# A change to a kernel

A Trainium2 kernel in raw Bass for eight cores. Each change is traced through the code before it is run; then its result is given, and at the end why.

## The inputs

From the reference program:

~~~python
D_MODEL = 1024
BATCH = 8
SEQ = 2048
DEPTH = 1
D_MIX = D_MODEL
CONV_DIM = D_MIX // 2
CONV_KSIZE = 3
SB_HEADS = 8
SB_HEAD_DIM = 64
SB_DIM = SB_HEADS * SB_HEAD_DIM
Q_BLOCK = 128
D_FF = 4 * D_MODEL
N_MOD = 6
EPS = 1e-6
IN_SPLITS = (CONV_DIM, 2 * CONV_DIM, 3 * CONV_DIM,
             3 * CONV_DIM + SB_DIM, 3 * CONV_DIM + 2 * SB_DIM)
D_IN = 3 * CONV_DIM + 3 * SB_DIM
def setup_inputs(seed: int = 0) -> dict:
    key = jax.random.key(seed)
    ks = jax.random.split(key, 20)
    f32 = jnp.float32
    nrm = lambda k, shape, s: jax.random.normal(k, shape, f32) * s
    return {
        "x": nrm(ks[0], (BATCH, SEQ, D_MODEL), 1.0),
        "c": nrm(ks[1], (BATCH, D_MODEL), 1.0),
        "w_ada": nrm(ks[2], (D_MODEL, N_MOD * D_MODEL), D_MODEL ** -0.5),
        "b_ada": nrm(ks[3], (N_MOD * D_MODEL,), 0.01),
        "norm1_g": 1.0 + nrm(ks[4], (D_MODEL,), 0.02),
        "w_in": nrm(ks[5], (D_MODEL, D_IN), D_MODEL ** -0.5),
        "conv_w": nrm(ks[6], (CONV_KSIZE, CONV_DIM), CONV_KSIZE ** -0.5),
        "q_norm_g": 1.0 + nrm(ks[7], (SB_HEAD_DIM,), 0.02),
        "k_norm_g": 1.0 + nrm(ks[8], (SB_HEAD_DIM,), 0.02),
        "conv_out_g": 1.0 + nrm(ks[9], (CONV_DIM,), 0.02),
        "attn_out_g": 1.0 + nrm(ks[10], (SB_DIM,), 0.02),
        "w_out": nrm(ks[11], (D_MIX, D_MODEL), D_MIX ** -0.5),
        "norm2_g": 1.0 + nrm(ks[12], (D_MODEL,), 0.02),
        "w_ff1": nrm(ks[13], (D_MODEL, D_FF), D_MODEL ** -0.5),
        "w_ff2": nrm(ks[14], (D_FF, D_MODEL), D_FF ** -0.5),
    }
~~~

## The kernel

This version passes the check below. Parts that the changes do not touch are left out, as marked.

~~~python
import numpy as np
import ml_dtypes
import concourse.bass as bass
import concourse.mybir as mybir
from contextlib import ExitStack
from concourse.bass_utils import run_bass_kernel_spmd
F32 = mybir.dt.float32
BF16 = mybir.dt.bfloat16
AF = mybir.ActivationFunctionType
ALU = mybir.AluOpType
S = 2048
D = 1024
DIN = 3072
DFF = 4096
NTT = 4
EPS = 1e-6
KB = 1024
NV = 96
V_C, V_BADA, V_G1, V_G2, V_CONV, V_GQ, V_GK, V_GMIX = 0, 8, 56, 64, 72, 84, 85, 86
C_ID, C_TRI, C_COMP, C_BLK, C_ONES, C_NEGM = 0, 128, 256, 384, 512, 640
SM_MODT = 0
SM_A1, SM_S1, SM_A2, SM_S2 = 48, 56, 64, 72
SM_SC32 = 80
SM_SS1, SM_RS1, SM_SS2, SM_RS2 = 88, 104, 120, 136
SM_SSM, SM_RSM = 152, 184
SM_HALO = 216
SM_C64, SM_EPS = 250, 251
UNITS = []
# ... lines 29 to 32 left out
NU = len(UNITS)
COMPS = [sum(1 for u in UNITS[:n] if u[2] > 0) for n in range(NU + 1)]
def qlo_of(n):
    i, c, kb = UNITS[n]
    return max(0, kb - 4 * i) * 128
FSTEPS = [(0, 0), (1, 0), (2, 0), (3, 0)] + [(q, t) for q in (3, 0, 1, 2) for t in (1, 2, 3)]
COST = {"T": 1.2, "Q": 4, "QB": 1.5, "V": 4, "C": 4, "SC": 1, "SA": 1, "A": 8, "B": 4, "O": 4, "N": 1.2, "F1": 4, "F2": 4, "W": 5, "NS": 2, "NN": 2}
GROUPS = ("T", "Q", "QB", "V", "C", "SC", "SA", "A", "B", "O", "N", "F1", "F2")
RATES = (9.8, 9.6, 9.2, 9.0)
PB_PRE = (0, 1, 2, 3, 4, 5, 6, 7)
PB_MID = (5, 6, 7)
def conv_tasks(t):
    return [("C", t, j, p, h) for j in range(4) for p in range(3) for h in range(2)]
def qv_tasks(t):
    out = []
    for m in range(4):
        out += [("Q", t, m, 0), ("Q", t, m, 1), ("V", t, m, 0), ("V", t, m, 1), ("Q", t, 4 + m, 0), ("Q", t, 4 + m, 1)]
    return out
def norm1_tasks(t):
    return [("X", t, 0), ("X", t, 1)] + [("T", t, kc) for kc in range(8)]
def mix(a, b):
    a = [a[i:i + 2] for i in range(0, len(a), 2)]
    b = [b[i:i + 2] for i in range(0, len(b), 2)]
    pos = [((i + 0.5) / len(a), 0, x) for i, x in enumerate(a)] + [((i + 0.5) / len(b), 1, x) for i, x in enumerate(b)]
    pos.sort(key=lambda e: e[:2])
    return [x for e in pos for x in e[2]]
def out_tasks(t):
    return [("O", t, tbi, fh, p) for tbi in range(4) for fh in range(2) for p in range(2)]
def norm2_tasks(t):
    return [("NN", t, b) for b in range(4)] + [("N", t, kc) for kc in range(8)]
def f1_tasks(s):
    return [("F1", s, ffc, h) for ffc in range(8) for h in range(2)]
def f2_tasks(s):
    return [("F2", s, tbi, fh, h) for tbi in range(4) for fh in range(2) for h in range(2)]
# ... lines 67 to 119 left out
def plan():
    sched, placed, later = [], {}, {}
    def place(task, step):
        sched[step].append(task)
        assert task not in placed
        placed[task] = step
        for f, lag in follow(task):
            later.setdefault(step + lag, []).append(f)
    def ready(task, step):
        return all(p in placed and placed[p] + lag <= step for p, lag in needs(task))
    def run(queue, step, quota, mid=False):
# ... lines 131 to 165 left out
    step = 0
# ... lines 167 to 181 left out
    for n, (i, c, kb) in enumerate(UNITS):
        if kb == 0:
            sa[first + n + 6] = ("SA", i, c)
    for n in range(NU + 6):
        s = first + n
        w = (512 - qlo_of(n)) / 512 if n < NU else 0.5
        if s in sa:
            later.setdefault(s, []).append(sa[s])
        credit = min(credit + RATES[UNITS[min(n, NU - 1)][0]] * (0.35 + w) / 1.2, 14)
        if xq and ready(xq[0], s):
            q.insert(0, xq.pop(0))
        if bs and n >= 6 and ready(bs[0], s):
            q.insert(0, bs.pop(0))
        credit -= run(q, s, credit, True)
    step = first + NU + 6
    mid_end = step
    q += [("RS", 1), ("RS", 2), ("RS", 3)]
# ... lines 199 to 215 left out
SCHED, FIRST, MID_END, PLACED = plan()
NSTEP = len(SCHED)
def on_act(task):
    k = task[0]
    if k == "T":
        return task[1] == 0 and task[2] % 2 == 0
    if k == "N":
        return task[1] > 0 and task[2] % 2 == 0
    if k == "F1":
        return task[1] >= 4
    return k == "QB"
def count():
# ... lines 228 to 233 left out
    for step in range(NSTEP):
        for task in SCHED[step]:
# ... lines 236 to 239 left out
            if g not in bank:
                if step < FIRST:
                    cand = [b for b in PB_PRE if b not in held]
                elif step < MID_END:
# ... lines 244 to 266 left out
    for step in range(NSTEP + 1):
# ... lines 268 to 312 left out
FILL, AEV, VEV, BANK, FREE = count()
LASTP = max(FILL[g] for g in FILL if PLACED.get(g, PLACED.get(g + (1,), 0)) < FIRST)
def build(nc):
    di = lambda n, s, d: nc.dram_tensor(n, s, d, kind="ExternalInput").ap()
# ... lines 317 to 325 left out
    out_d = nc.dram_tensor("out", [S, D], F32, kind="ExternalOutput").ap()
    es = ExitStack()
    sb = lambda n, s, d: es.enter_context(nc.sbuf_tensor(n, s, d))
    sem = lambda n: es.enter_context(nc.semaphore(n))
    AR = sb("arena", [128, 202 * KB // 2], BF16)
# ... lines 331 to 335 left out
    PS = [es.enter_context(nc.psum_tensor("ps%d" % i, [128, 1024], F32)) for i in range(4)]
    def bank(b):
        return PS[b // 2][:, (b % 2) * 512:(b % 2) * 512 + 512]
    def bank_bf(b):
        return PS[b // 2][:, (b % 2) * 512:(b % 2) * 512 + 256].bitcast(BF16)
    def pair(k):
        return PS[k][:].rearrange("p (a b) -> p a b", b=512)
    def view(off, shape, dt):
        n = 1
        for d_ in shape[1:]:
            n *= d_
        a = AR[:, off // 2:(off + n * (4 if dt == F32 else 2)) // 2]
        if dt == F32:
            a = a.bitcast(F32)
        if len(shape) == 3:
            a = a.rearrange("p (a b) -> p a b", b=shape[2])
        return a
    sm = lambda o, n=1: small[:, o:o + n]
    ident = cbf[:, C_ID:C_ID + 128]
    TRI = cbf[:, C_TRI:C_TRI + 128]
    COMP = cbf[:, C_COMP:C_COMP + 128]
    BLK = cbf[:, C_BLK:C_BLK + 128]
    ONES = cbf[:, C_ONES:C_ONES + 128]
    NEGM = cbf[:, C_NEGM:C_NEGM + 128]
# ... lines 360 to 363 left out
    ya = view(56 * KB, [128, 4, S], BF16)
    u_v = [view((72 + 4 * i) * KB, [128, 2, 512], F32) for i in range(3)]
    sp_v = [view((84 + 2 * i) * KB, [128, 2, 512], BF16) for i in range(2)]
    a_v = [view((88 + 2 * i) * KB, [128, 2, 512], BF16) for i in range(2)]
    r_v = view(92 * KB, [128, 2, 512], F32)
    xs0 = [view((72 + 4 * i) * KB, [128, D], F32) for i in range(4)]
    wqkv = view(96 * KB, [128, 8, 1536], BF16)
# ... lines 371 to 387 left out
    RING_OFF = [120, 128, 136, 152, 40, 48, 56, 64]
# ... lines 389 to 398 left out
    def x1(t, tbi):
        return x1_0[tbi // 2][:, tbi % 2, :] if t == 0 else x1_t[t][:, tbi, :]
    ZP, BP, OB = pair(0), pair(1), 4
# ... lines 402 to 411 left out
    p_fill, a_ev, v_ev = [sem(n) for n in ("p_fill", "a_ev", "v_ev")]
    p_z, a_u, a_sp, p_b, a_r, p_comp, v_a, p_o, v_ya, v_yasq = [sem(n) for n in (
        "p_z", "a_u", "a_sp", "p_b", "a_r", "p_comp", "v_a", "p_o", "v_ya", "v_yasq")]
    block = es.enter_context(nc.Block())
    last_of = lambda kinds, ts: max(v for g, v in FILL.items() if g[0] in kinds and g[1] in ts)
    QBS = sorted((g for g in FILL if g[0] == "QB"), key=lambda g: FILL[g])
    QIDX = {g[1:]: n for n, g in enumerate(QBS)}
    SAS = sorted((g for g in FILL if g[0] == "SA"), key=lambda g: FILL[g])
    SCS = sorted((g for g in FILL if g[0] == "SC"), key=lambda g: FILL[g])
# ... lines 421 to 423 left out
    def ring_of(s):
        if s < 4:
            return 0, s + 1
        return {3: (0, 4), 0: (4, 1), 1: (0, 5), 2: (4, 2)}[FSTEPS[s][0]]
    @block.sync
    def _(sp):
# ... lines 430 to 452 left out
        for t in range(1, 4):
            if t == 1:
                sp.wait_ge(p_z, NU)
            if t == 2:
                sp.wait_ge(p_o, NU)
            if t == 3:
                sp.wait_ge(v_a, NU)
            sp.dma_start(out=x1_t[t], in_=x_d[t * 512:(t + 1) * 512, :].rearrange("(b p) n -> p b n", p=128)).then_inc(ld_x1[t], 16)
        for t in range(4):
# ... lines 462 to 467 left out
        def ada_load(ci, h):
            pool.dma_start(out=wa[h], in_=wada_d[512 * h:512 * h + 512, ci * 512:(ci + 1) * 512].rearrange("(kc p) n -> p kc n", p=128)).then_inc(ld_wa[h], 16)
        def w1_load(q, h, slot):
            pool.dma_start(out=ring[slot], in_=wff1_d[512 * h:512 * h + 512, q * 1024:(q + 1) * 1024].rearrange("(kc p) n -> p kc n", p=128)).then_inc(ld_ring[slot], 16)
        def w2_load(q, h, slot):
            pool.dma_start(out=ring[slot], in_=wff2_d[q * 1024 + 512 * h:q * 1024 + 512 * h + 512, :].rearrange("(kc p) n -> p kc n", p=128)).then_inc(ld_ring[slot], 16)
# ... lines 474 to 509 left out
    def _(pe):
        def bank_free(g):
            p = FREE[g]
            if p is None:
                return
            if p[0] == "QB" or p[0] in ("T", "N", "F1") and on_act(p):
                pe.wait_ge(a_ev, AEV[p])
            elif p[0] == "Q":
                pe.wait_ge(v_ev, VEV[("QB",) + p[1:]])
            else:
                after = {"F2": 1, "F1": 1}.get(p[0], 0)
                if p[0] == "C":
                    after = (0, 4, 1)[p[3]]
                pe.wait_ge(v_ev, VEV[p] - after)
        def h_ready(t):
            pe.wait_ge(v_ev, VEV[("T", t, 7)])
            if t == 0:
                pe.wait_ge(a_ev, AEV[("T", 0, 6)])
        def fill(task):
            k = task[0]
            if k == "T":
                t, kc = task[1:]
                if kc == 0:
                    pe.wait_ge(v_ev, VEV[("XN", t, 1)])
                if kc == 0 and t == 0:
                    pe.wait_ge(ld_cbf, 16)
                bank_free(task)
                for tbi in range(4):
                    last = pe.transpose(bank_bf(BANK[task])[:, tbi * 128:(tbi + 1) * 128], xn[:, tbi, kc * 128:(kc + 1) * 128], ident)
                last.then_inc(p_fill, 1)
            if k == "Q":
                t, it, h = task[1:]
                g = task[:-1]
                if h == 0:
                    bank_free(g)
                    h_ready(t)
                    if t == 0:
                        pe.wait_ge(ld_wqkv, 16)
                for kc in range(4 * h, 4 * h + 4):
                    last = pe.matmul(bank(BANK[g]), lhsT=wqkv[:, kc, it * 128:it * 128 + 128], rhs=hT[t % 2][:, kc, :], start=kc == 0, stop=kc == 7)
                if h == 1:
                    last.then_inc(p_fill, 1)
            if k == "QB":
                t, it = task[1:]
                bank_free(task)
                pe.wait_ge(a_ev, AEV[("Q", t, it)])
                n = QIDX[(t, it)]
                pe.matmul(bank(BANK[task]), lhsT=BLK, rhs=sq[n % 2 if t == 0 else 0], start=True, stop=True).then_inc(p_fill, 1)
            if k == "V":
                t, tbi, h = task[1:]
                g = task[:-1]
                if h == 0:
                    bank_free(g)
                    h_ready(t)
                    if t == 0:
                        pe.wait_ge(ld_wqkv, 16)
                for kc in range(4 * h, 4 * h + 4):
                    last = pe.matmul(bank(BANK[g]), lhsT=hT[t % 2][:, kc, tbi * 128:(tbi + 1) * 128], rhs=wqkv[:, kc, 1024:1536], start=kc == 0, stop=kc == 7)
                if h == 1:
                    last.then_inc(p_fill, 1)
            if k == "C":
                t, j, p, h = task[1:]
                g = task[:-1]
                f = (1, 2, 0)[p]
                if h == 0:
                    bank_free(g)
                    h_ready(t)
                    if t == 0:
                        pe.wait_ge(ld_wcon, 16)
                for kc in range(4 * h, 4 * h + 4):
                    last = pe.matmul(bank(BANK[g]), lhsT=wcon[:, kc, f * 512 + j * 128:f * 512 + (j + 1) * 128], rhs=hT[t % 2][:, kc, :], start=kc == 0, stop=kc == 7)
                if h == 1:
                    last.then_inc(p_fill, 1)
            if k == "SC":
                t, j = task[1:]
                bank_free(task)
                pe.wait_ge(v_ev, VEV[("C", t, j, 2)])
                for tbi in range(4):
                    last = pe.matmul(bank(BANK[task])[:, tbi:tbi + 1], lhsT=ysq[:, tbi * 128:(tbi + 1) * 128], rhs=ONES[:, 0:1], start=True, stop=True)
                last.then_inc(p_fill, 1)
            if k == "SA":
                t, c = task[1:]
                bank_free(task)
                pe.wait_ge(v_yasq, 4 * t + c + 1)
                for tbi in range(4):
                    last = pe.matmul(bank(BANK[task])[:, tbi:tbi + 1], lhsT=yasq[:, tbi * 128:(tbi + 1) * 128], rhs=ONES[:, 0:1], start=True, stop=True)
                last.then_inc(p_fill, 1)
            if k == "A":
                ci = task[1]
                bank_free(task)
                pe.wait_ge(v_scb, 9)
                pe.wait_ge(ld_wa0[ci // 2], 16)
                b, col = bank(BANK[task]), ci % 2 * 512
                for jj in range(4):
                    for kc in range(8):
                        last = pe.matmul(b[:, jj:jj + 1], lhsT=wa0[ci // 2][:, kc, col + jj * 128:col + (jj + 1) * 128], rhs=scbf[:, kc:kc + 1], start=kc == 0, stop=kc == 7)
                last.then_inc(p_fill, 1)
            if k == "B":
                ci, h = task[1:]
                bank_free(task)
                pe.wait_ge(ld_wa[h], 16 * (ci - 3))
                b = bank(BANK[task])
                if ci // 2 in (2, 5):
                    for kc in range(4):
                        last = pe.matmul(b, lhsT=scb[:, 4 * h + kc, :], rhs=wa[h][:, kc, :], start=kc == 0, stop=kc == 3)
                else:
                    for jj in range(4):
                        for kc in range(4):
                            last = pe.matmul(b[:, jj:jj + 1], lhsT=wa[h][:, kc, jj * 128:(jj + 1) * 128], rhs=scbf[:, 4 * h + kc:4 * h + kc + 1], start=kc == 0, stop=kc == 3)
                last.then_inc(p_fill, 1)
            if k == "O":
                t, tbi, fh, p = task[1:]
                bank_free(task)
                if (tbi, fh, p) == (0, 0, 0):
                    pe.wait_ge(v_ev, VEV[("W", 7)])
                src = (yc, ya)[p]
                for j in range(4):
                    last = pe.matmul(bank(BANK[task]), lhsT=src[:, j, t * 512 + tbi * 128:t * 512 + (tbi + 1) * 128], rhs=wog[:, 4 * p + j, fh * 512:(fh + 1) * 512], start=j == 0, stop=j == 3)
                last.then_inc(p_fill, 1)
            if k == "N":
                t, kc = task[1:]
                if kc == 0:
                    pe.wait_ge(v_ev, VEV[("NN", t, 3)])
                bank_free(task)
                for tbi in range(4):
                    last = pe.transpose(bank_bf(BANK[task])[:, tbi * 128:(tbi + 1) * 128], xn2[:, tbi, kc * 128:(kc + 1) * 128], ident)
                last.then_inc(p_fill, 1)
            if k == "F1":
                s, ffc, h = task[1:]
                q, t = FSTEPS[s]
                g = task[:-1]
                base, loads = ring_of(s)
                if h == 0:
                    bank_free(g)
                    if ffc == 0:
                        pe.wait_ge(ld_ring[base], 16 * loads)
                        pe.wait_ge(ld_ring[base + 1], 16 * loads)
                        pe.wait_ge(v_ev, VEV[("N", t, 7)])
                        if t:
                            pe.wait_ge(a_ev, AEV[("N", t, 6)])
                for kc in range(4 * h, 4 * h + 4):
                    last = pe.matmul(bank(BANK[g]), lhsT=ring[base + h][:, kc % 4, ffc * 128:(ffc + 1) * 128], rhs=h2T[t][:, kc, :], start=kc == 0, stop=kc == 7)
                if h == 1:
                    last.then_inc(p_fill, 1)
            if k == "F2":
                s, tbi, fh, h = task[1:]
                g = task[:-1]
                base, loads = ring_of(s)
                if h == 0:
                    bank_free(g)
                    if (tbi, fh) == (0, 0):
                        pe.wait_ge(ld_ring[base + 2], 16 * loads)
                        pe.wait_ge(ld_ring[base + 3], 16 * loads)
                        pe.wait_ge(v_ev, VEV[("F1", s, 7)])
                for ffc in range(4 * h, 4 * h + 4):
                    last = pe.matmul(bank(BANK[g]), lhsT=gT[s % 2][:, ffc, tbi * 128:(tbi + 1) * 128], rhs=ring[base + 2 + h][:, ffc % 4, fh * 512:(fh + 1) * 512], start=ffc == 0, stop=ffc == 7)
                if h == 1:
                    last.then_inc(p_fill, 1)
        def scores(n):
            i, c, kb = UNITS[n]
            qlo = qlo_of(n)
            diag = kb >= 4 * i
            if n:
                pe.wait_ge(a_u, n)
            if n == 0:
                pe.wait_ge(v_ev, max(VEV[g] for g in VEV if g in FILL and FILL[g] <= LASTP))
                pe.wait_ge(a_ev, max(AEV[g] for g in AEV if g in FILL and FILL[g] <= LASTP))
            if kb == 4 * i + 3:
                pe.wait_ge(v_ev, max(VEV[("QB", i, c)], VEV[("QB", i, 4 + c)]))
            for h in range(2):
                last = pe.matmul(ZP[:, h, qlo:512], lhsT=k_v[64 * h:64 * h + 64, c, kb * 128:(kb + 1) * 128], rhs=q_v[i % 2][64 * h:64 * h + 64, c, qlo:512],
                                 start=True, stop=not diag, tile_position=(64 * h, 0), skip_group_check=True)
                if diag:
                    last = pe.matmul(ZP[:, h, qlo:qlo + 128], lhsT=ident, rhs=NEGM, start=False, stop=True, skip_group_check=True)
            last.then_inc(p_z, 1)
        for step in range(NSTEP):
            n = step - FIRST - 3
            if 0 <= n < NU and UNITS[n][2] > 0:
                qlo = qlo_of(n)
                pe.wait_ge(a_r, n + 1)
                for h in range(2):
                    last = pe.matmul(BP[:, h, qlo:512], lhsT=COMP, rhs=sp_v[n % 2][:, h, qlo:512], start=False, stop=False, skip_group_check=True)
                last.then_inc(p_comp, 1)
            n = step - FIRST - 2
            if 0 <= n < NU:
                qlo = qlo_of(n)
                first = UNITS[n][2] == 4 * UNITS[n][0] + 3
                pe.wait_ge(a_sp, n + 1)
                if n:
                    pe.wait_ge(a_r, n)
                for h in range(2):
                    last = pe.matmul(BP[:, h, qlo:512], lhsT=TRI, rhs=sp_v[n % 2][:, h, qlo:512], start=first, stop=False, skip_group_check=True)
                last.then_inc(p_b, 1)
            n = step - FIRST - 4
            if 0 <= n < NU:
                i, c, kb = UNITS[n]
                qlo = qlo_of(n)
                first = kb == 4 * i + 3
                pe.wait_ge(v_a, n + 1)
                if first and n:
                    pe.wait_ge(v_ya, 4 * i + c)
                if kb >= 4 * i and c == 0:
                    pe.wait_ge(v_ev, VEV[("V", i, kb - 4 * i)])
                for h in range(2):
                    hh = 2 * c + h
                    last = pe.matmul(bank(OB)[64 * h:64 * h + 64, qlo:512], lhsT=v_v[:, kb, hh * 64:(hh + 1) * 64], rhs=a_v[n % 2][:, h, qlo:512],
                                     start=first, stop=kb == 0, tile_position=(0, 64 * h), skip_group_check=True)
                last.then_inc(p_o, 1)
            if 0 <= step - FIRST < NU:
                scores(step - FIRST)
            if step == MID_END:
                pe.wait_ge(a_u, NU)
                pe.wait_ge(a_r, NU)
                pe.wait_ge(v_ya, 16)
            for task in SCHED[step]:
                fill(task)
    @block.scalar
    def _(act):
        def part(task):
            k = task[0]
            if k == "X" and task[1] == 0:
                e = AEV[task]
                for b in range(2 * task[2], 2 * task[2] + 2):
                    act.wait_ge(ld_xs0[b], 16)
                    act.activation(out=xn[:, b, :], in_=xs0[b], func=AF.Square, accum_out=sm(SM_SS1 + b), scale=float(D) ** -0.5).then_inc(a_ev, 1)
            if k == "XR":
                t, p = task[1:]
                e, col = AEV[task], 4 * t + 2 * p
                if t == 0:
                    act.wait_ge(a_ev, AEV[("X", t, p)])
                else:
                    act.wait_ge(v_ev, VEV[("X", t, p)])
                act.activation(out=sm(SM_SS1 + col, 2), in_=sm(SM_SS1 + col, 2), func=AF.Ln, bias=sm(SM_EPS)).then_inc(a_ev, 1)
                act.wait_ge(a_ev, e - 1)
                act.activation(out=sm(SM_RS1 + col, 2), in_=sm(SM_SS1 + col, 2), func=AF.Exp, scale=-0.5).then_inc(a_ev, 1)
            if k == "T" and on_act(task):
                t, kc = task[1:]
                if kc == 0:
                    act.wait_ge(v_mod1, 2)
                act.wait_ge(p_fill, FILL[task])
                act.activation(out=hT[0][:, kc, :], in_=bank_bf(BANK[task]), func=AF.Identity, scale=sm(SM_A1 + kc), bias=sm(SM_S1 + kc)).then_inc(a_ev, 1)
            if k == "Q" and task[3] == 1:
                t, it = task[1:3]
                g = task[:-1]
                n = QIDX[(t, it)]
                act.wait_ge(p_fill, FILL[g])
                if t == 0 and n >= 2:
                    act.wait_ge(p_fill, FILL[QBS[n - 2]])
                if t:
                    act.wait_ge(p_fill, FILL[QBS[n - 1]])
                act.activation(out=sq[n % 2 if t == 0 else 0], in_=bank(BANK[g]), func=AF.Square).then_inc(a_ev, 1)
            if k == "QB":
                t, it = task[1:]
                e, n = AEV[task], QIDX[(t, it)]
                act.wait_ge(p_fill, FILL[task])
                if n >= 2:
                    act.wait_ge(v_ev, VEV[QBS[n - 2]])
                act.activation(out=rin[n % 2], in_=bank(BANK[task]), func=AF.Ln, bias=sm(SM_C64)).then_inc(a_ev, 1)
                act.wait_ge(a_ev, e - 1)
                act.activation(out=rin[n % 2], in_=rin[n % 2], func=AF.Exp, scale=-0.5).then_inc(a_ev, 1)
            if k == "RS":
                t = task[1]
                e = AEV[task]
                act.wait_ge(v_ev, VEV[("SC", t, 3)])
                act.wait_ge(v_ev, VEV[("SA", t, 3)])
                act.activation(out=sm(SM_SSM + 8 * t, 8), in_=sm(SM_SSM + 8 * t, 8), func=AF.Ln, scale=1.0 / 512, bias=sm(SM_EPS)).then_inc(a_ev, 1)
                act.wait_ge(a_ev, e - 1)
                act.activation(out=sm(SM_RSM + 8 * t, 8), in_=sm(SM_SSM + 8 * t, 8), func=AF.Exp, scale=-0.5).then_inc(a_ev, 1)
            if k == "NS" and task[1]:
                t, tbi = task[1:]
                act.wait_ge(v_ev, VEV[("O", t, tbi, 1, 1)])
                act.wait_ge(p_fill, FILL[("F1", 3, 7)])
                if t > 1:
                    act.wait_ge(a_ev, AEV[("NS", t - 1, tbi)])
                act.activation(out=junk2[:, tbi, :], in_=x1(t, tbi), func=AF.Square, accum_out=sm(SM_SS2 + 4 * t + tbi), scale=float(D) ** -0.5).then_inc(a_ev, 1)
            if k == "NR":
                t = task[1]
                e = AEV[task]
                if t:
                    act.wait_ge(a_ev, max(AEV[("NS", t, b)] for b in range(4)))
                else:
                    act.wait_ge(v_ev, VEV[("NS", t, 3)])
                act.activation(out=sm(SM_SS2 + 4 * t, 4), in_=sm(SM_SS2 + 4 * t, 4), func=AF.Ln, bias=sm(SM_EPS)).then_inc(a_ev, 1)
                act.wait_ge(a_ev, e - 1)
                act.activation(out=sm(SM_RS2 + 4 * t, 4), in_=sm(SM_SS2 + 4 * t, 4), func=AF.Exp, scale=-0.5).then_inc(a_ev, 1)
            if k == "N" and on_act(task):
                t, kc = task[1:]
                act.wait_ge(p_fill, FILL[task])
                if kc == 0:
                    act.wait_ge(v_ev, VEV[("AF",)])
                    if t == 3:
                        act.wait_ge(p_fill, last_of(("O",), (3,)))
                act.activation(out=h2T[t][:, kc, :], in_=bank_bf(BANK[task]), func=AF.Identity, scale=sm(SM_A2 + kc), bias=sm(SM_S2 + kc)).then_inc(a_ev, 1)
            if k == "F1" and on_act(task) and task[3] == 1:
                g = task[:-1]
                n = F1S.index(g)
                act.wait_ge(p_fill, FILL[g])
                act.wait_ge(v_ev, VEV[F1S[n - 2]])
                act.activation(out=r32[n % 2], in_=bank(BANK[g]), func=AF.Relu).then_inc(a_ev, 1)
        act.wait_ge(ld_vecs, 16)
        act.activation(out=sm(SM_SC32, 8), in_=vecs[:, V_C:V_C + 8], func=AF.Silu).then_inc(a_sc, 1)
        act.wait_ge(v_const, 4)
        for step in range(NSTEP + 1):
            n = step - FIRST - 1
            if 0 <= n < NU:
                qlo = qlo_of(n)
                if n == 0:
                    act.wait_ge(v_ev, VEV[("XN", 0, 1)])
                act.wait_ge(p_z, n + 1)
                if n >= 3:
                    act.wait_ge(v_a, n - 2)
                act.activation(out=u_v[n % 3][:, :, qlo:512], in_=ZP[:, :, qlo:512], func=AF.Exp, scale=8.0).then_inc(a_u, 1)
            for task in (SCHED[step - 1] if step else []):
                part(task)
            n = step - FIRST - 2
            if 0 <= n < NU:
                qlo = qlo_of(n)
                act.wait_ge(p_b, n + 1)
                if n:
                    act.wait_ge(v_a, n)
                act.activation(out=r_v[:, :, qlo:512], in_=BP[:, :, qlo:512], func=AF.Exp, scale=-1.0).then_inc(a_r, 1)
            n = step - FIRST - 1
            if 0 <= n < NU:
                qlo = qlo_of(n)
                act.wait_ge(a_u, n + 1)
                if n >= 2:
                    act.wait_ge(p_b, n - 1)
                    act.wait_ge(p_comp, COMPS[n - 1])
                act.activation(out=sp_v[n % 2][:, :, qlo:512], in_=u_v[n % 3][:, :, qlo:512], func=AF.Ln, bias=1.0).then_inc(a_sp, 1)
    @block.vector
    def _(dve):
        cw = lambda j, k: vecs[:, V_CONV + 3 * j + k:V_CONV + 3 * j + k + 1]
        def part(task):
            k = task[0]
            if k == "X" and task[1]:
                t, p = task[1:]
                dve.wait_ge(p_fill, FILL[("T", t - 1, 7)])
                for b in range(2 * p, 2 * p + 2):
                    dve.wait_ge(ld_xs[b % 2], 16 * (2 * (t - 1) + p + 1))
                    dve.scalar_tensor_tensor(out=xn[:, b, :], in0=xs[b % 2], scalar=1.0 / D, in1=xs[b % 2], op0=ALU.mult, op1=ALU.mult, accum_out=sm(SM_SS1 + 4 * t + b)).then_inc(v_ev, 1)
            if k == "XN":
                t, p = task[1:]
                dve.wait_ge(a_ev, AEV[("XR", t, p)])
                for b in range(2 * p, 2 * p + 2):
                    dve.tensor_scalar_mul(out=xn[:, b, :], in0=xs[b % 2] if t else xs0[b], scalar1=sm(SM_RS1 + 4 * t + b)).then_inc(v_ev, 1)
            if k == "T" and not on_act(task):
                t, kc = task[1:]
                if kc < 2 and t >= 2:
                    dve.wait_ge(p_fill, last_of(("Q", "V", "C"), (t - 2,)))
                dve.wait_ge(p_fill, FILL[task])
                dve.tensor_scalar(out=hT[t % 2][:, kc, :], in0=bank_bf(BANK[task]), scalar1=sm(SM_A1 + kc), scalar2=sm(SM_S1 + kc), op0=ALU.mult, op1=ALU.add).then_inc(v_ev, 1)
            if k == "QB":
                t, it = task[1:]
                f, c = it // 4, it % 4
                dst = q_v[t % 2][:, c, :] if f == 0 else k_v[:, c, t * 512:(t + 1) * 512]
                if f == 0 and t >= 2:
                    dve.wait_ge(p_z, units_to(t - 2))
                dve.wait_ge(a_ev, AEV[task])
                dve.scalar_tensor_tensor(out=dst, in0=bank(BANK[("Q", t, it)]), scalar=vecs[:, V_GQ + f:V_GQ + f + 1], in1=rin[QIDX[(t, it)] % 2], op0=ALU.mult, op1=ALU.mult).then_inc(v_ev, 1)
            if k == "V" and task[3] == 1:
                t, tbi = task[1:3]
                dve.wait_ge(p_fill, FILL[task[:-1]])
                dve.tensor_copy(v_v[:, 4 * t + tbi, :], bank(BANK[task[:-1]])).then_inc(v_ev, 1)
            if k == "C" and task[4] == 1:
                t, j, p = task[1:4]
                g = task[:-1]
                e, b = VEV[g], bank(BANK[g])
                if p == 0:
                    dve.wait_ge(p_fill, FILL[g])
                    dve.tensor_copy(csb, b).then_inc(v_ev, 1)
                if p == 1:
                    if t == 0:
                        dve.memset(cu[:, 0:2], 0.0).then_inc(v_ev, 1)
                    else:
                        dve.tensor_copy(cu[:, 0:2], sm(SM_HALO + 2 * j, 2)).then_inc(v_ev, 1)
                    dve.wait_ge(p_fill, FILL[g])
                    dve.wait_ge(v_ev, VEV[("C", t, j, 0)])
                    dve.tensor_tensor(out=cu[:, 2:514], in0=b, in1=csb, op=ALU.mult).then_inc(v_ev, 1)
                    dve.wait_ge(v_ev, e - 4)
                    dve.tensor_scalar_mul(out=acc, in0=cu[:, 2:514], scalar1=cw(j, 2)).then_inc(v_ev, 1)
                    dve.wait_ge(v_ev, e - 3)
                    dve.scalar_tensor_tensor(out=acc, in0=cu[:, 1:513], scalar=cw(j, 1), in1=acc, op0=ALU.mult, op1=ALU.add).then_inc(v_ev, 1)
                    dve.wait_ge(v_ev, e - 2)
                    dve.scalar_tensor_tensor(out=acc, in0=cu[:, 0:512], scalar=cw(j, 0), in1=acc, op0=ALU.mult, op1=ALU.add).then_inc(v_ev, 1)
                    dve.tensor_copy(sm(SM_HALO + 2 * j, 2), cu[:, 512:514]).then_inc(v_ev, 1)
                if p == 2:
                    ydst = yc[:, j, t * 512:(t + 1) * 512]
                    dve.wait_ge(p_fill, FILL[g])
                    dve.wait_ge(v_ev, VEV[("C", t, j, 1)])
                    dve.tensor_tensor(out=ydst, in0=b, in1=acc, op=ALU.mult).then_inc(v_ev, 1)
                    dve.wait_ge(v_ev, e - 1)
                    n = SCS.index(("SC", t, j))
                    if n:
                        dve.wait_ge(p_fill, FILL[SCS[n - 1]])
                    dve.tensor_tensor(out=ysq, in0=ydst, in1=ydst, op=ALU.mult).then_inc(v_ev, 1)
            if k in ("SC", "SA"):
                t, j = task[1:]
                col = sm(SM_SSM + 8 * t + (4 if k == "SA" else 0), 4)
                dve.wait_ge(p_fill, FILL[task])
                if j == 0:
                    dve.tensor_copy(col, bank(BANK[task])[:, 0:4]).then_inc(v_ev, 1)
                else:
                    dve.wait_ge(v_ev, VEV[(k, t, j - 1)])
                    dve.tensor_tensor(out=col, in0=bank(BANK[task])[:, 0:4], in1=col, op=ALU.add).then_inc(v_ev, 1)
            if k == "A":
                ci = task[1]
                dve.wait_ge(p_fill, FILL[task])
                dve.tensor_tensor(out=sm(SM_MODT + 4 * ci, 4), in0=bank(BANK[task])[:, 0:4], in1=vecs[:, V_BADA + 4 * ci:V_BADA + 4 * ci + 4], op=ALU.add).then_inc(v_ev, 1)
                if ci == 3:
                    dve.wait_ge(v_ev, VEV[("A", 3)])
                    dve.scalar_tensor_tensor(out=sm(SM_A1, 8), in0=sm(SM_MODT + 8, 8), scalar=1.0, in1=vecs[:, V_G1:V_G1 + 8], op0=ALU.add, op1=ALU.mult).then_inc(v_mod1, 1)
                    dve.tensor_copy(sm(SM_S1, 8), sm(SM_MODT, 8)).then_inc(v_mod1, 1)
                    dve.wait_ge(v_mod1, 2)
            if k == "B":
                ci, h = task[1:]
                kind, half = ci // 2, ci % 2
                b = bank(BANK[task])
                dve.wait_ge(p_fill, FILL[task])
                if kind == 2:
                    dve.wait_ge(ld_g1b, 16)
                if kind == 5:
                    dve.wait_ge(ld_g2b, 16)
                if h:
                    dve.wait_ge(v_ev, VEV[("B", ci, 0)])
                if kind in (2, 5):
                    dst = g1b[:, half * 512:(half + 1) * 512]
                    dve.tensor_tensor(out=dst, in0=b, in1=dst, op=ALU.add).then_inc(v_ev, 1)
                else:
                    dst = sm(SM_MODT + 4 * ci, 4)
                    dve.tensor_tensor(out=dst, in0=b[:, 0:4], in1=dst if h else vecs[:, V_BADA + 4 * ci:V_BADA + 4 * ci + 4], op=ALU.add).then_inc(v_ev, 1)
            if k == "AF":
                e = VEV[task]
                dve.wait_ge(v_ev, max(VEV[("B", ci, 1)] for ci in range(6, 10)))
                dve.scalar_tensor_tensor(out=sm(SM_A2, 8), in0=sm(SM_MODT + 32, 8), scalar=1.0, in1=vecs[:, V_G2:V_G2 + 8], op0=ALU.add, op1=ALU.mult).then_inc(v_ev, 1)
                dve.tensor_copy(sm(SM_S2, 8), sm(SM_MODT + 24, 8)).then_inc(v_ev, 1)
            if k == "W":
                kc = task[1]
                dve.wait_ge(ld_wo[kc % 2], 16 * (kc // 2 + 1))
                if kc == 0:
                    dve.wait_ge(v_ev, VEV[("B", 5, 1)])
                    dve.wait_ge(p_fill, last_of(("Q", "V"), (3,)))
                dve.scalar_tensor_tensor(out=wog[:, kc, :], in0=wo32[kc % 2], scalar=vecs[:, V_GMIX + kc:V_GMIX + kc + 1], in1=g1b, op0=ALU.mult, op1=ALU.mult).then_inc(v_ev, 1)
            if k == "O":
                t, tbi, fh, p = task[1:]
                dst = x1(t, tbi)[:, fh * 512:(fh + 1) * 512]
                dve.wait_ge(p_fill, FILL[task])
                if (tbi, fh, p) == (0, 0, 0):
                    dve.wait_ge(ld_x1[t], 16 if t else 32)
                    dve.wait_ge(a_ev, AEV[("RS", t)])
                if p:
                    dve.wait_ge(v_ev, VEV[("O", t, tbi, fh, 0)])
                dve.scalar_tensor_tensor(out=dst, in0=bank(BANK[task]), scalar=sm(SM_RSM + 8 * t + 4 * p + tbi), in1=dst, op0=ALU.mult, op1=ALU.add).then_inc(v_ev, 1)
            if k == "NS" and task[1] == 0:
                t, tbi = task[1:]
                dve.wait_ge(v_ev, VEV[("O", t, tbi, 1, 1)])
                dve.scalar_tensor_tensor(out=xn2[:, tbi, :], in0=x1(t, tbi), scalar=1.0 / D, in1=x1(t, tbi), op0=ALU.mult, op1=ALU.mult, accum_out=sm(SM_SS2 + 4 * t + tbi)).then_inc(v_ev, 1)
            if k == "NN":
                t, tbi = task[1:]
                dve.wait_ge(a_ev, AEV[("NR", t)])
                if t:
                    dve.wait_ge(p_fill, FILL[("N", t - 1, 7)])
                dve.tensor_scalar_mul(out=xn2[:, tbi, :], in0=x1(t, tbi), scalar1=sm(SM_RS2 + 4 * t + tbi)).then_inc(v_ev, 1)
            if k == "N" and not on_act(task):
                t, kc = task[1:]
                dve.wait_ge(p_fill, FILL[task])
                if kc < 2:
                    dve.wait_ge(v_ev, VEV[("AF",)])
                    if t == 3:
                        dve.wait_ge(p_fill, last_of(("O",), (3,)))
                dve.tensor_scalar(out=h2T[t][:, kc, :], in0=bank_bf(BANK[task]), scalar1=sm(SM_A2 + kc), scalar2=sm(SM_S2 + kc), op0=ALU.mult, op1=ALU.add).then_inc(v_ev, 1)
            if k == "F1" and task[3] == 1:
                s, ffc = task[1:3]
                g = task[:-1]
                e, n = VEV[g], F1S.index(g)
                if s >= 2:
                    dve.wait_ge(p_fill, FILL[("F2", s - 2, 3, 1)])
                if on_act(task):
                    dve.wait_ge(a_ev, AEV[g])
                    r = r32[n % 2]
                else:
                    dve.wait_ge(p_fill, FILL[g])
                    r = r32[0]
                    if n:
                        dve.wait_ge(v_ev, VEV[F1S[n - 1]])
                    dve.tensor_scalar_max(out=r, in0=bank(BANK[g]), scalar1=0.0).then_inc(v_ev, 1)
                    dve.wait_ge(v_ev, e - 1)
                dve.tensor_tensor(out=gT[s % 2][:, ffc, :], in0=r, in1=r, op=ALU.mult).then_inc(v_ev, 1)
            if k == "F2" and task[4] == 1:
                s, tbi, fh = task[1:4]
                g = task[:-1]
                e, t = VEV[g], FSTEPS[s][1]
                dst = x1(t, tbi)[:, fh * 512:(fh + 1) * 512]
                dve.wait_ge(p_fill, FILL[g])
                n = F2S.index(g)
                dve.wait_ge(v_ev, VEV[F2S[n - 1]] if n else VEV[("B", 11, 1)])
                dve.tensor_tensor(out=tmpf, in0=bank(BANK[g]), in1=gate2_b[:, fh * 512:(fh + 1) * 512], op=ALU.mult).then_inc(v_ev, 1)
                dve.wait_ge(v_ev, e - 1)
                dve.tensor_tensor(out=dst, in0=dst, in1=tmpf, op=ALU.add).then_inc(v_ev, 1)
        dve.memset(sm(SM_EPS), EPS).then_inc(v_const, 1)
        dve.memset(sm(SM_C64), 64.0 * EPS).then_inc(v_const, 1)
        dve.memset(sm(SM_SS1, 16), 0.0).then_inc(v_const, 1)
        dve.memset(sm(SM_SS2, 16), 0.0).then_inc(v_const, 1)
        dve.wait_ge(a_sc, 1)
        dve.wait_ge(ld_cbf, 16)
        dve.tensor_copy(scbf[:], sm(SM_SC32, 8)).then_inc(v_scb, 1)
        for kc in range(8):
            dve.tensor_scalar_mul(out=scb[:, kc, :], in0=ONES, scalar1=sm(SM_SC32 + kc)).then_inc(v_scb, 1)
        for step in range(NSTEP + 1):
            n = step - FIRST - 3
            if 0 <= n < NU:
                qlo = qlo_of(n)
                dve.wait_ge(a_r, n + 1)
                if n >= 2:
                    dve.wait_ge(p_o, n - 1)
                dve.tensor_tensor(out=a_v[n % 2][:, :, qlo:512], in0=u_v[n % 3][:, :, qlo:512], in1=r_v[:, :, qlo:512], op=ALU.mult).then_inc(v_a, 1)
            for task in (SCHED[step - 1] if step else []):
                part(task)
            n = step - FIRST - 4
            if 0 <= n < NU and UNITS[n][2] == 0:
                i, c, kb = UNITS[n]
                m = 4 * i + c
                dst = ya[:, c, i * 512:(i + 1) * 512]
                dve.wait_ge(p_o, n + 1)
                dve.tensor_copy(dst, bank(OB)).then_inc(v_ya, 1)
                dve.wait_ge(v_ya, m + 1)
                if m:
                    dve.wait_ge(p_fill, FILL[SAS[m - 1]])
                dve.tensor_tensor(out=yasq, in0=dst, in1=dst, op=ALU.mult).then_inc(v_yasq, 1)
    es.close()
def prep_inputs(inputs):
    f = lambda a: np.ascontiguousarray(np.asarray(a, dtype=np.float32))
    x = f(inputs["x"])
    c = f(inputs["c"])
    b_ada = f(inputs["b_ada"])
    conv_w = f(inputs["conv_w"])
    shared = {
        "b_ada": b_ada,
        "w_ada": f(inputs["w_ada"]),
        "w_in": f(inputs["w_in"]),
        "w_out": f(inputs["w_out"]),
        "w_ff1": f(inputs["w_ff1"]),
        "w_ff2": f(inputs["w_ff2"]),
    }
    cb = np.zeros((128, 768), np.float32)
    ar = np.arange(128)
    cb[:, C_ID:C_ID + 128] = np.eye(128)
    cb[:, C_TRI:C_TRI + 128] = (ar[:, None] >= ar[None, :])
    cb[:, C_COMP:C_COMP + 128] = (ar[:, None] < ar[None, :])
    cb[:, C_BLK:C_BLK + 128] = ((ar[:, None] // 64) == (ar[None, :] // 64))
    cb[:, C_ONES:C_ONES + 128] = 1.0
    cb[:, C_NEGM:C_NEGM + 128] = np.where(ar[:, None] >= ar[None, :], -30000.0, 0.0)
    shared["cbf"] = cb.astype(ml_dtypes.bfloat16)
    col = lambda v, n: np.asarray(v, np.float32).reshape(n, 128).T
    in_maps = []
    for b in range(x.shape[0]):
        vecs = np.zeros((128, NV), np.float32)
        vecs[:, V_C:V_C + 8] = col(c[b], 8)
        vecs[:, V_BADA:V_BADA + 48] = col(b_ada, 48)
        vecs[:, V_G1:V_G1 + 8] = col(inputs["norm1_g"], 8)
        vecs[:, V_G2:V_G2 + 8] = col(inputs["norm2_g"], 8)
        vecs[:, V_CONV:V_CONV + 12] = conv_w.reshape(3, 4, 128).transpose(2, 1, 0).reshape(128, 12)
        vecs[:, V_GQ] = np.tile(f(inputs["q_norm_g"]), 2)
        vecs[:, V_GK] = np.tile(f(inputs["k_norm_g"]), 2)
        vecs[:, V_GMIX:V_GMIX + 8] = col(np.concatenate([f(inputs["conv_out_g"]), f(inputs["attn_out_g"])]), 8)
        m = dict(shared)
        m["x"] = x[b]
        m["vecs"] = vecs
        in_maps.append(m)
    return in_maps
_CACHE = {}
def kernel(**inputs):
    in_maps = prep_inputs(inputs)
    if "nc" not in _CACHE:
        nc = bass.Bass("TRN2", target_bir_lowering=False)
        build(nc)
        _CACHE["nc"] = nc
    nc = _CACHE["nc"]
    res = run_bass_kernel_spmd(nc, in_maps, core_ids=list(range(8)))
    out = np.stack([np.asarray(r["out"], dtype=np.float32) for r in res.results], axis=0)
    return out
~~~

## The check

Each version is built for the chip and then run in the instruction-level simulator with its race detector on. The run must end, and the outputs must be finite and agree with the reference within bounds. A version can fail by a data race, a semaphore race, a deadlock, NaN or inf, wrong values, a read of memory that it has not written, or a refusal by the build. The simulator fills memory that was never written with NaN and refuses most reads of bytes that still belong to an earlier tile.

## Change 1, to the kernel above

~~~diff
--- before.py
+++ after.py
@@ -700,8 +700,8 @@
                 for h in range(2):
                     last = pe.matmul(BP[:, h, qlo:512], lhsT=TRI, rhs=sp_v[n % 2][:, h, qlo:512], start=first, stop=False, skip_group_check=True)
                 last.then_inc(p_b, 1)
-            n = step - FIRST - 4
-            if 0 <= n < NU:
+            odd = step - FIRST - 4
+            for n in ((odd - 1, odd) if 0 < odd < NU and odd % 2 == 1 else ()):
                 i, c, kb = UNITS[n]
                 qlo = qlo_of(n)
                 first = kb == 4 * i + 3
@@ -1005,6 +1005,12 @@
                 dve.tensor_tensor(out=tmpf, in0=bank(BANK[g]), in1=gate2_b[:, fh * 512:(fh + 1) * 512], op=ALU.mult).then_inc(v_ev, 1)
                 dve.wait_ge(v_ev, e - 1)
                 dve.tensor_tensor(out=dst, in0=dst, in1=tmpf, op=ALU.add).then_inc(v_ev, 1)
+        def weights(n):
+            qlo = qlo_of(n)
+            dve.wait_ge(a_r, n + 1)
+            if n >= 2:
+                dve.wait_ge(p_o, n - 1)
+            dve.tensor_tensor(out=a_v[n % 2][:, :, qlo:512], in0=u_v[n % 3][:, :, qlo:512], in1=r_v[:, :, qlo:512], op=ALU.mult).then_inc(v_a, 1)
         dve.memset(sm(SM_EPS), EPS).then_inc(v_const, 1)
         dve.memset(sm(SM_C64), 64.0 * EPS).then_inc(v_const, 1)
         dve.memset(sm(SM_SS1, 16), 0.0).then_inc(v_const, 1)
@@ -1016,14 +1022,12 @@
             dve.tensor_scalar_mul(out=scb[:, kc, :], in0=ONES, scalar1=sm(SM_SC32 + kc)).then_inc(v_scb, 1)
         for step in range(NSTEP + 1):
             n = step - FIRST - 3
-            if 0 <= n < NU:
-                qlo = qlo_of(n)
-                dve.wait_ge(a_r, n + 1)
-                if n >= 2:
-                    dve.wait_ge(p_o, n - 1)
-                dve.tensor_tensor(out=a_v[n % 2][:, :, qlo:512], in0=u_v[n % 3][:, :, qlo:512], in1=r_v[:, :, qlo:512], op=ALU.mult).then_inc(v_a, 1)
+            if 0 <= n < NU and n % 2 == 1:
+                weights(n)
             for task in (SCHED[step - 1] if step else []):
                 part(task)
+            if 0 <= n < NU and n % 2 == 0:
+                weights(n)
             n = step - FIRST - 4
             if 0 <= n < NU and UNITS[n][2] == 0:
                 i, c, kb = UNITS[n]
~~~

### Trace

1. The diff, hunk by hunk.
 - PE, PV stage: `n = step - FIRST - 4` becomes `for n in ((odd - 1, odd) if 0 < odd < NU and odd % 2 == 1 else ())`. It touches bank `OB`, reads of `v_v` and `a_v`, waits on `v_a`, `v_ya` and `v_ev`, and increments of `p_o`.
 - DVE: a new function `weights(n)` holds the old body, with the same waits on `a_r` and `p_o`, the same operands and the same `v_a` increment.
 - DVE step loop: odd n calls `weights` before `part`. Even n calls it after `part`, still before the `ya` evacuation.

2. Coverage of the PE loop. UNITS is left out, but `v_ya` counts 16 groups, `first` is kb == 4i+3 and the end is kb == 0, so groups have 4, 8, 12 or 16 units over four values of c. That gives NU = 160, with every group starting at an even n and ending at an odd n. With offset odd = 1 the pair is (0,1); with 3, (2,3); with 81, (80,81); with 159, (158,159). Offset 0 and even offsets give nothing. All 160 units run once, in order, so `p_o` is still n+1 after unit n. The last pair is at step FIRST+163, before MID_END = FIRST+166. The loop reassigns `n`, `i`, `c`, `qlo` and `first`; after it `scores(step - FIRST)` uses none of them.

3. Coverage on DVE. At step FIRST+3, n = 0 runs after the parts; at FIRST+4, n = 1 runs before them; at FIRST+162, n = 159. Issue order across steps stays 0, 1, 2, and so on, so `v_a` = n+1 still means that `weights(n)` is done. `weights` is defined inside the vector block beside `part`, before its first call, and closes over `dve`, `a_v`, `u_v` and `r_v`. Its operands are unchanged.

4. Can `a_v` be overwritten before its reader finishes? There are two slots. `weights(2)` writes slot 0 and waits `p_o` >= 1, which is PV(0). `weights(3)` writes slot 1 and waits `p_o` >= 2, which is PV(1). `weights(82)` waits `p_o` >= 81, PV(80). The Trainium skill's tensor engine page states that matmuls complete in program order, so the increment on unit n's last matmul covers both heads. The reader side is `pe.wait_ge(v_a, n + 1)`, kept for each of the two units in a pair. Both directions are ordered.

5. `u_v` and `r_v`. The ACT write of `u_v[n % 3]` waits `v_a` >= n-2, so `weights(n-3)`, the slot's last reader, is done. The ACT write of `r_v` waits `v_a` >= n, so `weights(n-1)` is done. `weights(n)` waits `a_r` >= n+1, and r(n) follows `p_b` n+1, which follows sp(n), which follows u(n). These counts do not depend on where in the step the multiply sits.

6. Does pairing create a cycle? For even m, offsets counted from FIRST: PV(m) now issues at PE step m+5, with PV(m+1). `weights(m+1)`, at DVE step m+4, needs `p_o` >= m, PV(m-1), issued at PE step m+3. So the pair's `v_a` >= m+2 does not depend on PV(m).
 `weights(m+2)`, at DVE step m+5, needs PV(m). Before reaching it at m+5, PE passes comp(m+2), with `a_r` >= m+3, and TRI(m+3), with `a_sp` >= m+4. r(m+2) needs `v_a` >= m+2, which is `weights(m+1)`. sp(m+3) needs u(m+3), which needs `v_a` >= m+1, and `p_b` >= m+2. None reaches `weights(m+2)`. First numbers: PV(0) and PV(1), at step 5, need `v_a` 2; `weights(1)` has no `p_o` wait; `weights(2)` then takes `p_o` >= 1.

7. Does delaying even weights behind `part` create a cycle? At DVE step m+3 the parts are those of `SCHED[FIRST+m+2]`, and their fills sit at PE step m+2. To reach them PE passes comp(m-1) (`a_r` >= m), TRI(m) (`a_r` >= m, `a_sp` >= m+1), no PV, and `scores(m+2)` (`a_u` >= m+2). u(m+1) is at ACT step m+2 and needs `v_a` >= m-1, `weights(m-2)`, already issued. TRI(m) needs r(m-1), with `v_a` >= m-1. Nothing there needs `weights(m)`.

8. Could a DVE part wait on an ACT part that is itself behind `weights(m)`? A QB part waits `AEV[task]`, whose ACT part belongs to ACT step m+3. ACT order there is u(m+2), parts, r(m+1), sp(m+2). u(m+2) needs `v_a` >= m, which is `weights(m-1)`, an odd one issued at DVE step m+2. Before that, r(m) at ACT step m+2 needs the same `v_a` >= m. Only r(m+1) needs `weights(m)`, and it comes after the ACT parts. The ACT parts wait on `v_ev` from DVE parts, which now sit ahead of `weights(m)`, or on PE fills. This closes too, with one step to spare.

9. Last trips. `weights(158)` is at DVE step 161 after its parts, and r(159), at ACT step 161, waits `v_a` >= 159 after ACT's parts. `weights(159)` at DVE step 162 needs `p_o` >= 158, PV(157), at PE step 161. PE step 161 passes comp(158), `a_r` >= 159, r(158) at ACT step 160, which needs `v_a` >= 158. TRI(159) there needs `a_r` >= 159 also. The pair (158,159) at PE step 163 needs `v_a` 160. At MID_END, `a_r` >= 160 and `v_ya` >= 16 follow.

10. Evacuation of `OB`. The last unit of a group, n = 3, is evacuated at DVE step 7 with `p_o` >= 4; its pair (2,3) is at PE step 7. In that DVE step the order is now parts, `weights(4)` with `p_o` >= 3, then the evacuation; PE needs only `v_a` >= 4 for the pair. The next group's first unit, 4, runs at PE step 9 and waits `v_ya` >= 1. As a group starts on the even member and ends on the odd member, no pair straddles two groups. The `start=first` matmul therefore cannot touch the bank while DVE reads it.

11. Parts now run ahead of `weights(m)`, losing its earlier waits on `a_r` and `p_o` as cover. Printed mid parts carry their own: `q_v` rewrites wait `p_z`, hT waits `last_of`, W waits `p_fill`, bank reads wait `p_fill`, or `a_ev` in the QB part. The `v_ev` numbering is unaffected, since `weights` increments only `v_a`. Later reuse of attention space by the `x1_t` DMA loads waits for `p_z`, `p_o` or `v_a` at NU, still reached. The arena offsets and DMA waits in left-out lines, and count, follow, needs, plan and run in part, cannot be examined.

12. Weighing. No printed race, semaphore fault or cycle was found; PSUM accumulation order is unchanged and so are the values. The riskiest new access is the rewrite of `a_v[0]` by `weights(m+2)` while PV(m) runs a step later; `dve.wait_ge(p_o, n - 1)` closes it, and `weights(m+1)` needs only PV(m-1), so that wait can be met. The remaining doubt is a left-out wait. The forecast is that the version passes.

Verdict before the run: it passes the check (chance of passing: 90 in 100).

### Result

The version passed the check. It also gave the right result on a Trainium2 chip.

## Why change 1 passed

A near version deadlocked:

~~~text
DeadlockException: Deadlock detected!
simulate(): machine quiescent with 5 timeline(s) still parked — deadlock:
  Core 0: DVE waits for PE, PE waits for DVE.
  Core 0: DVE is stuck at I-9578 (EventSemaphore, just before kernel.py:1024): p_o (Sem145) is 6 and must be >= 7. PE I-856 (Matmult, kernel.py:715) would add 1, but comes 12 instructions after I-844, where PE is stuck; 153 more instructions would add to it.
  Core 0: PE is stuck at I-844 (EventSemaphore, just before kernel.py:557): v_ev (Sem137) is 62 and must be >= 63. DVE I-9582 (TensorTensor, kernel.py:936) would add 1, but comes 4 instructions after I-9578, where DVE is stuck; 767 more instructions would add to it.
[cut]
~~~

From that version to this one:

~~~diff
--- before.py
+++ after.py
@@ -1006,4 +1006,10 @@
                 dve.wait_ge(v_ev, e - 1)
                 dve.tensor_tensor(out=dst, in0=dst, in1=tmpf, op=ALU.add).then_inc(v_ev, 1)
+        def weights(n):
+            qlo = qlo_of(n)
+            dve.wait_ge(a_r, n + 1)
+            if n >= 2:
+                dve.wait_ge(p_o, n - 1)
+            dve.tensor_tensor(out=a_v[n % 2][:, :, qlo:512], in0=u_v[n % 3][:, :, qlo:512], in1=r_v[:, :, qlo:512], op=ALU.mult).then_inc(v_a, 1)
         dve.memset(sm(SM_EPS), EPS).then_inc(v_const, 1)
         dve.memset(sm(SM_C64), 64.0 * EPS).then_inc(v_const, 1)
@@ -1017,12 +1023,10 @@
         for step in range(NSTEP + 1):
             n = step - FIRST - 3
-            if 0 <= n < NU:
-                qlo = qlo_of(n)
-                dve.wait_ge(a_r, n + 1)
-                if n >= 2:
-                    dve.wait_ge(p_o, n - 1)
-                dve.tensor_tensor(out=a_v[n % 2][:, :, qlo:512], in0=u_v[n % 3][:, :, qlo:512], in1=r_v[:, :, qlo:512], op=ALU.mult).then_inc(v_a, 1)
+            if 0 <= n < NU and n % 2 == 1:
+                weights(n)
             for task in (SCHED[step - 1] if step else []):
                 part(task)
+            if 0 <= n < NU and n % 2 == 0:
+                weights(n)
             n = step - FIRST - 4
             if 0 <= n < NU and UNITS[n][2] == 0:
~~~

The place that could most easily break is an even unit's wait on a paired PV. `for n in ((odd - 1, odd) if 0 < odd < NU and odd % 2 == 1 else ())` moves PV(6) to step FIRST+11, after every `fill(task)` of step FIRST+10. `weights(8)` belongs to DVE step FIRST+11 and waits `p_o` >= 7, which PV(6) supplies. The DVE parts of that step are those of `SCHED[FIRST+10]`.

In the near version all multiplies stood before `part(task)`. Its message shows DVE parked on `p_o` 6, needing 7, which is `dve.wait_ge(p_o, n - 1)` at n = 8. PE is parked on `v_ev` 62, needing 63, 12 instructions before its next `p_o` increment, which is PV(6). The `v_ev` increment lies 4 instructions behind the parked DVE wait. Line 557 is the QB matmul in `fill`, whose only `v_ev` wait is in `bank_free(task)`, and line 936 is the B evacuation in the DVE `part`. The 12 instructions are that fill's `a_ev` wait and matmul, comp(8), TRI(9) and PV(6) with their waits, so this is the last fill of step FIRST+10. So a PE bank wait in a fill of step FIRST+10 needs a DVE part queued behind `weights(8)`.

The passing version puts `if 0 <= n < NU and n % 2 == 0:` after the parts, so that part runs first. Odd units may stay in front: `weights(9)`, at FIRST+12, needs PV(7), issued at FIRST+11 before that step's fills. The deciding rule, that each queue stops at its first unmet wait, comes from the code order and the message.

The trace in hindsight. Steps 6 to 8 carried the forecast, but the real hazard was only partly closed. Step 6 lists what PE passes before the pair, "comp(m+2) ... and TRI(m+3)", and concludes "None reaches weights(m+2)". The list omits the fills of step m+4, whose `v_ev` waits made the near version's cycle; they are met because the even multiply now follows the parts. Step 8 applies that order to ACT parts only. Step 12's "needs only PV(m-1)" holds among the PVs alone: `weights(m+1)` also waits `a_r` >= m+2. Step 2 rests on the left-out UNITS for 160 and the even group starts; step 10 builds on it. Step 10's claim that PE "needs only" the `v_a` count for the pair (2,3) is false: a diagonal unit with c == 0 also waits `pe.wait_ge(v_ev, VEV[("V", i, kb - 4 * i)])`. Step 11's doubt about left-out waits is settled for this run, in the simulator and in the reported chip result.

To carry over. When a consumer is delayed to every second step, check each in-order queue for a wait on it that stands ahead of work the consumer's own engine needs first, fills and their bank waits included.
